# A change to a kernel

A Trainium2 kernel in raw Bass. Each change is traced through the code before it is run; then its result is given, and at the end why.

## The inputs

From the reference program:

~~~python
D_MODEL = 1024
BATCH = 1
SEQ = 256
DEPTH = 2
DEC_BATCH = 1
DEC_SEQ = 256
PAST_LEN = 128
RET_HEADS = 4
RET_HEAD_DIM = 128
RET_WIDTH = RET_HEADS * RET_HEAD_DIM
DIFF_HEADS = 4
DIFF_HEAD_DIM = 64
DIFF_V_DIM = 2 * DIFF_HEAD_DIM
DIFF_WIDTH = DIFF_HEADS * DIFF_V_DIM
MIX_WIDTH = RET_WIDTH + DIFF_WIDTH
IN_COLS = 4 * RET_WIDTH + 3 * DIFF_WIDTH
D_FF = 2816
CHUNK = 128
Q_BLOCK = 128
REL_BUCKETS = 32
REL_MAX_DIST = 128
ROPE_BASE = 10000.0
EPS = 1e-6
kernel_name = "hybrid_retention_diffattn_macaron_encoder"
_drawn_inputs = setup_inputs
def setup_inputs(seed: int = 0) -> dict:
    key = jax.random.key(seed)
    ks = jax.random.split(key, 24)
    f32 = jnp.float32
    nrm = lambda k, s, sc: jax.random.normal(k, s, f32) * sc
    gain = lambda k, s: 1.0 + 0.02 * jax.random.normal(k, s, f32)
    gamma = 1.0 - 2.0 ** (-5.0 - np.arange(RET_HEADS, dtype=np.float32))
    base_logit = jnp.asarray(np.log(gamma / (1.0 - gamma)), f32)
    decay_logit = jnp.broadcast_to(base_logit, (DEPTH, 2, RET_HEADS)) + 0.01 * jax.random.normal(ks[8], (DEPTH, 2, RET_HEADS), f32)
    return {
        "x_prompt": jax.random.normal(ks[0], (BATCH, SEQ, D_MODEL), f32),
        "x_sample": jax.random.normal(ks[1], (DEC_BATCH, DEC_SEQ, D_MODEL), f32),
        "ffn1_norm": gain(ks[2], (DEPTH, D_MODEL)),
        "ffn1_wg": nrm(ks[3], (DEPTH, D_MODEL, D_FF), D_MODEL ** -0.5),
        "ffn1_wu": nrm(ks[4], (DEPTH, D_MODEL, D_FF), D_MODEL ** -0.5),
        "ffn1_wd": nrm(ks[5], (DEPTH, D_FF, D_MODEL), D_FF ** -0.5),
        "mix_norm": gain(ks[6], (DEPTH, D_MODEL)),
        "w_in": nrm(ks[7], (DEPTH, D_MODEL, IN_COLS), D_MODEL ** -0.5),
        "ret_decay_logit": decay_logit,
        "ret_gn_g": gain(ks[9], (DEPTH, RET_WIDTH)),
        "diff_qn_g": gain(ks[10], (DEPTH, 2, DIFF_HEAD_DIM)),
        "diff_kn_g": gain(ks[11], (DEPTH, 2, DIFF_HEAD_DIM)),
        "diff_lambda": nrm(ks[12], (DEPTH, 4, DIFF_HEAD_DIM), 0.1),
        "diff_subln_g": gain(ks[13], (DEPTH, DIFF_V_DIM)),
        "rel_bias_table": nrm(ks[14], (REL_BUCKETS, DIFF_HEADS), 0.1),
        "w_out": nrm(ks[15], (DEPTH, MIX_WIDTH, D_MODEL), MIX_WIDTH ** -0.5),
        "ffn2_norm": gain(ks[16], (DEPTH, D_MODEL)),
        "ffn2_wg": nrm(ks[17], (DEPTH, D_MODEL, D_FF), D_MODEL ** -0.5),
        "ffn2_wu": nrm(ks[18], (DEPTH, D_MODEL, D_FF), D_MODEL ** -0.5),
        "ffn2_wd": nrm(ks[19], (DEPTH, D_FF, D_MODEL), D_FF ** -0.5),
        "final_norm": gain(ks[20], (DEPTH, D_MODEL)),
    }
def setup_inputs(seed=0):
    import zlib
    import numpy as np
    out = dict(_drawn_inputs(seed))
    spreads = {}
    factors = {'ffn1_norm': 3.123,
     'ret_gn_g': 5.029,
     'diff_qn_g': 4.049,
     'diff_kn_g': 4.202,
     'diff_subln_g': 3.411,
     'ffn2_norm': 5.377}
    for name, (base, spread) in spreads.items():
        noise = np.random.default_rng([zlib.crc32(name.encode()), seed]).standard_normal(out[name].shape)
        drawn = base * np.exp(spread * noise) if base else spread * noise
        out[name] = __import__('jax').numpy.asarray(drawn.astype(out[name].dtype))
    for name, factor in factors.items():
        out[name] = (out[name] * factor).astype(out[name].dtype)
    return out
~~~

## The kernel

This version passes the check below. Parts that the changes do not touch are left out, as marked.

~~~python
import math
from contextlib import ExitStack
import numpy as np
import concourse.bass as bass
from concourse import mybir
F32 = mybir.dt.float32
F32R = mybir.dt.float32r
ALU = mybir.AluOpType
ACT = mybir.ActivationFunctionType
AX = mybir.AxisListType
P = 128
DEPTH = 2
SEQ = 256
BATCHES = 2
T = SEQ * BATCHES
D_MODEL = 1024
KD = D_MODEL // P
D_FF = 2816
NF = D_FF // P
CHUNKS = (8, 8, 6)
HEADS = 4
QT = SEQ // P
EPS = 1e-6
WIN = SEQ + P
# ... lines 25 to 27 left out
UT = 8
SLOTS = 4
# ... lines 30 to 32 left out
CLASSIC = 2
FAST = NF - CLASSIC
KH = KD // 2
PAIRED = 2
JS = UT // 2
E_DOWN = 2 * CLASSIC
E_ATT = E_DOWN + KD
E_OUT = E_ATT + PROJ_TILES
E_FFN2 = E_OUT + KD
# ... lines 42 to 47 stand in the diff
for _c in range(len(CHUNKS)):
    BLOCKS += [("t", _c, _i) for _i in range(0 if _c else CLASSIC, CHUNKS[_c])]
    if _c < PAIRED:
        BLOCKS += [("d", _c, _q) for _q in range(KD // 2)]
# ... lines 52 to 58 left out
def down_unit(f, k):
    return E_FFN[f] + E_DOWN + k
RAW_AT, TILES_OF = {}, []
# ... lines 62 to 118 left out
for _name, _n in (("mix_g", KD), ("ffn2_g", KD), ("final_g", KD), ("next_ffn1_g", KD), ("qn_g", 1), ("kn_g", 1),
                  ("subln_g", 1), ("gn_g", HEADS), ("decay", 2 * HEADS), ("lam_init", 1), ("lam_rest", 1)):
    PAR[_name] = slice(_at, _at + _n)
    _at += _n
N_PAR = _at
H_UPDATES = KD * (2 * len(CHUNKS) + 1)
STATS = 1 + 8 + HEADS + HEADS + 1 + 1
DVE_STEPS = 63
EARLY = 6
# ... lines 128 to 133 stand in the diff
    with ExitStack() as ctx:
        def sb(name, shape, dt=F32):
            return ctx.enter_context(nc.sbuf_tensor(name, shape, dt))
        def bank(name, shape):
# ... lines 138 to 143 left out
        a_hi = sb("a_hi", [P, UT, T], F32R)
        a_lo = sb("a_lo", [P, UT, T], F32R)
# ... lines 146 to 148 left out
        acc = sb("acc", [P, T])
        rms = sb("rms", [P, T])
        cs = sb("cs", [P, 2, T])
        bias = sb("bias", [P, HEADS, WIN])
# ... lines 153 to 157 left out
        ones = sb("ones", [P, P])
# ... lines 159 to 162 left out
        eps = sb("eps", [P, 1])
        fin_gain = sb("fin_gain", [P, KD])
# ... lines 165 to 169 left out
        with ExitStack() as ffn_only:
# ... lines 171 to 177 left out
            up = sb_ffn("up", [P, T])
# ... lines 179 to 202 left out
        pool_h = [a_t[:, :, :].rearrange("p a b -> p (a b)"), o_r[:, :]]
# ... lines 204 to 210 left out
        banks = [bank(f"bank{i}", [P, T]) for i in range(2)]
        pair = bank("pair", [P, 2, T])
        banks += [pair[:, 0, :], pair[:, 1, :]] + [bank(f"bank{i}", [P, T]) for i in range(4, 8)]
        banks = [b[:, :] if i not in (2, 3) else b for i, b in enumerate(banks)]
        gate_up = [(banks[0], banks[1]), (banks[2], banks[3])]
        down = [banks[2], banks[3]]
        odd_out, s14 = banks[2], banks[3]
        first_p6 = odd_out[:, 0:SEQ]
        prod = {1: banks[0][:, 0:SEQ], 2: banks[1][:, 0:SEQ], 6: banks[1][:, SEQ:T], 5: banks[4][:, 0:SEQ],
                7: banks[4][:, SEQ:T], 3: banks[5][:, 0:SEQ], 4: banks[5][:, SEQ:T]}
        proj = [banks[0], banks[1], banks[5]] + [banks[(t - 1) % 2] for t in range(3, PROJ_TILES)]
        out_banks = [banks[i] for i in (1, 0, 4, 5, 2, 3, 4, 5)]
        turned, o_diff, stat, o_ret = banks[4], banks[5], banks[6], banks[7]
# ... lines 224 to 229 stand in the diff
        row_dram = nc.dram_tensor("bias_rows", (HEADS, LINE), F32, kind="Internal").ap()
        line_dram = nc.dram_tensor("bias_lines", (HEADS, P, LINE), F32, kind="Internal").ap()
        per_layer = {}
        def signal(name, count):
            handle = sem(name)
            per_layer[id(handle)] = count
            return handle
        def at(signal_, l, n):
            count = per_layer[id(signal_)]
            return l * count + n if count else n
        raw_in = [signal(f"raw_in{s}", 16 * n) for s, n in enumerate(RAW_LOADS)]
        hi_done = signal("hi_done", UNITS)
        lo_done = signal("lo_done", UNITS)
# ... lines 243 to 249 left out
        sq_hi = signal("sq_hi", 4 * HEADS)
        sq_lo = signal("sq_lo", 4 * HEADS)
        lines_done = signal("lines_done", 0)
        lines_ready = signal("lines_ready", 0)
# ... lines 254 to 261 stand in the diff
        sq_done = signal("sq_done", 3 * KD)
        acc_done = signal("acc_done", 3 * KD)
        sq_next_done = signal("sq_next_done", KD)
        acc_next_done = signal("acc_next_done", KD)
# ... lines 266 to 272 left out
        stat_done = signal("stat_done", STATS)
        stat_free = signal("stat_free", STATS)
        rms_ready = signal("rms_ready", 4)
# ... lines 276 to 318 left out
        out_done = signal("out_done", KD * 3)
# ... lines 320 to 350 left out
        out_dma = signal("out_dma", 0)
# ... lines 352 to 359 left out
        def h_update(f, c, k):
            return (f * (len(CHUNKS) + 1) + c) * KD + k
        def down_output(f, k):
            return 2 * f * KD + k
# ... lines 364 to 367 left out
        def raw_block(b, which, half):
            at_ = (2 * which + half) * KH * P
            return raw_of(b)[:, at_:at_ + KH * P]
        def t4_slot(b):
            return FAST_SLOTS[b % 2][0 if first_pair(b) else 2]
# ... lines 373 to 379 stand in the diff
                if E_FFN[f] + E_DOWN <= e < E_FFN[f] + E_ATT:
                    return DOWN_SLOT[(e - E_FFN[f] - E_DOWN) % KD]
            return (e - E_ATT) % SLOTS
# ... lines 383 to 400 left out
        def stat_index(which, i=0):
            order = [("mix", 0)]
            for t in range(STEPS):
                if 1 <= t <= PROJ_TILES and TILES[t - 1][0] in ("dk", "dq"):
                    order.append(("qk", 2 * TILES[t - 1][1] + (TILES[t - 1][0] == "dq")))
                if (hd := at_step(subln_at, HEADS, t)) is not None:
                    order.append(("sub", hd))
                if (hd := at_step(ret_var_at, HEADS, t)) is not None:
                    order.append(("ret", hd))
            order += [("ffn2", 0), ("final", 0)]
            assert len(order) == STATS
            return order.index((which, i))
        block = ctx.enter_context(nc.Block())
        @block.sync
        def _(sp):
            def load(l, key, src, tiles):
                r = RAW_AT[key]
                before = RAW_BEFORE[min(l, 1), key]
                if before:
                    l_ = l + before[0] - min(l, 1)
                    if before[1][0] == "e":
                        sp.wait_ge(lo_done, at(lo_done, l_, before[1][1] + 1))
# ... lines 423 to 431 left out
            def opening():
                sp.dma_start(pr[:, PAR["next_ffn1_g"]], par[DEPTH - 1][:, PAR["next_ffn1_g"]])\
                    .then_inc(first_gain_in, 16)
                for e in range(2 * CLASSIC):
                    load(0, ("e", e), gate_source(0, 0, e // 2, e % 2), UT)
                    if e == 0:
                        for k in range(0, KD, 2):
                            sp.dma_start(h[:, k, :], x[:, k, :]).then_inc(x_in[k], 16)
            def load_ffn(l, f):
# ... lines 441 to 445 left out
                if f == 1:
                    sp.wait_ge(h_ready, at(h_ready, l, len(CHUNKS) * KD + KD))
                for b, (kind, c, n) in enumerate(BLOCKS):
# ... lines 449 to 454 left out
                    if f == 0 and b == CHUNKS[0] - CLASSIC - 1:
                        sp.wait_ge(up_ready, at(up_ready, l, 1))
                        sp.wait_ge(mix_lo_done, at(mix_lo_done, l, 8))
                        if l == 0:
                            sp.wait_ge(lines_done, at(lines_done, 0, 1))
                        sp.dma_start(pr[:, :], par[l]).then_inc(par_in, 16)
                        sp.dma_start(cs[:, :, :], cossin).then_inc(par_in, 16)
                        for half in range(2):
                            sp.dma_start(lam_rows[half], lam_vec[l][:, 0, half * P:(half + 1) * P]).then_inc(par_in, 16)
                        sp.dma_start(o_d[:, 0:WIN], rel[0]).then_inc(par_in, 16)
                        sp.dma_start(o_r[:, 0:WIN], rel[1]).then_inc(par_in, 16)
                        if l == 0:
                            for dst, src in ((ident[:, :], ident_in), (centre[:, :], centre_in)):
                                sp.dma_start(dst, src).then_inc(const_in, 16)
                n = CHUNKS[-1]
                for k in range(KD):
                    load(l, ("e", down_unit(f, k)), down_source(l, f, len(CHUNKS) - 1, k)[:, 0:n * P], n)
            for l in range(DEPTH):
                load_ffn(l, 0)
                for t in range(PROJ_TILES):
                    load(l, ("e", E_ATT + t), w_p[l * PROJ_TILES + t], UT)
# ... lines 476 to 488 stand in the diff
            pool.memset(blocks[:, :], 0.0).then_inc(consts, 1)
            pool.memset(eps[:, :], EPS).then_inc(consts, 1)
            pool.memset(rms[:, :], 1.0).then_inc(consts, 1)
# ... lines 492 to 495 left out
            pool.tensor_copy(ones_r[:, :], ones[:, :]).then_inc(consts_r, 1)
            pool.tensor_copy(blocks_r[:, :], blocks[:, :]).then_inc(consts_r, 1)
            def columns(ap):
# ... lines 499 to 505 stand in the diff
                    ins = pool.tensor_tensor(columns(lo_[:, part, :]), source[:, part.start * P:part.stop * P],
                                             columns(hi[:, part, :]).bitcast(F32), ALU.subtract)
                ins.then_inc(lo_done, 1)
            def lo_gate(l, f, b):
                m = index(f, b)
                pool.wait_ge(g_hi, at(g_hi, l, m + 1))
                hi, lo_ = w_tiles(FAST_SLOTS[b % 2][0])
                pool.tensor_tensor(columns(lo_), raw_tiles(RAW_AT["t", m, 0], UT), columns(hi).bitcast(F32),
# ... lines 514 to 523 left out
            def lo_differences(l, f, b):
                pool.wait_ge(t13_hi, at(t13_hi, l, index(f, b) + 1))
                hi, lo_ = w_tiles(FAST_SLOTS[b % 2][1])
# ... lines 527 to 530 left out
            def lo_b22(l, f, b):
                pool.wait_ge(b22_hi, at(b22_hi, l, index(f, b) + 1))
                hi, lo_ = w_tiles(FAST_SLOTS[b % 2][2], KH, KH)
# ... lines 534 to 565 left out
            def lo_square(l, which, i):
                squares, hi, lo_, n = split_square(which, i)
                pool.wait_ge(sq_hi, at(sq_hi, l, n + 1))
                pool.tensor_tensor(lo_, squares, hi.bitcast(F32), ALU.subtract).then_inc(sq_lo, 1)
            def attention(l):
                for t in range(AHEAD):
                    lo(l, E_ATT + t)
                for t in range(STEPS):
                    if t < PROJ_TILES:
# ... lines 575 to 577 left out
                        lo(l, E_ATT + AHEAD + t)
# ... lines 579 to 581 left out
                        lo_square(l, "ret", hd_n)
                for o in range(AHEAD, KD):
                    lo(l, E_OUT + o)
            for l in range(DEPTH):
# ... lines 586 to 595 stand in the diff
                hi, lo_ = w_tiles(w[0], 1, w[1])
                pe.matmul(out, hi[:, 0, :], m_hi, start=first, stop=False)
                pe.matmul(out, hi[:, 0, :], m_lo, start=False, stop=False)
                return pe.matmul(out, lo_[:, 0, :], m_hi, start=False, stop=last)
            def warm(count):
                for _i in range(count):
                    pe.matmul(stat[:, 0:P], ones[:, :], ones[:, :], start=True, stop=True)
# ... lines 603 to 605 left out
            def fresh_product(l, out, u, s, m_hi, m_lo):
# ... lines 607 to 610 left out
                pe.wait_ge(lo_done, at(lo_done, l, u + 1))
                for k in range(UT):
                    last = pe.matmul(out, w_lo[:, s, k, :], m_hi[:, k, :], start=False, stop=k == UT - 1)
                return last
            def first_two(l, outs, u, n0, done, between=None):
# ... lines 616 to 625 left out
                for s in range(2):
                    pe.wait_ge(lo_done, at(lo_done, l, u + s + 1))
# ... lines 628 to 634 left out
                for s in range(2):
                    for k in range(EARLY, KD):
                        if s == 0:
                            tile(k)
                        last = three(outs[s], (s, k), hg_hi[:, k, :], hg_lo[:, k, :], False, k == KD - 1)
# ... lines 640 to 642 left out
            def first_units():
# ... lines 644 to 678 left out
                for k in range(KD):
                    last = weight_low(1, k, k == KD - 1)
                last.then_inc(gu_done, 1)
            def product(out, s, m_hi, m_lo, tiles, before=None):
                for k in range(tiles):
                    if before:
                        before(k)
                    last = three(out, (s, k), m_hi[:, k, :], m_lo[:, k, :], k == 0, k == tiles - 1)
# ... lines 687 to 696 left out
            def split_statistic(l, weights, which, i):
                _, hi, lo, n = split_square(which, i)
# ... lines 699 to 727 left out
            def fast_product(q, w, half, m_hi, m_lo, ks=range(KH), out=None):
                for k in ks:
                    last = three(prod[q] if out is None else out, (w, KH * half + k), m_hi[:, k, :], m_lo[:, k, :], k == 0, k == KH - 1)
                if ks[-1] == KH - 1:
                    last.then_inc(p_done[q], 1)
            def blocks_of(rows, half):
                tokens = slice(rows * SEQ, (rows + 1) * SEQ)
                ks = slice(half * KH, (half + 1) * KH)
                return hg_hi[:, ks, tokens], hg_lo[:, ks, tokens]
            def gated_of(parity, rows):
                tokens = slice(rows * SEQ, (rows + 1) * SEQ)
                return [t[:, :, :].rearrange("p (j e) t -> p j e t", e=2)[:, :, parity, tokens] for t in (a_hi, a_lo)]
            def operand(kind, q):
# ... lines 741 to 744 left out
                if q in (3, 5):
                    tokens = slice(0, SEQ) if q == 5 else slice(SEQ, T)
# ... lines 747 to 822 left out
            def down_part(l, f, k, ks):
                c, n = len(CHUNKS) - 1, CHUNKS[-1]
                if ks[0] == 0:
                    pe.wait_ge(lo_done, at(lo_done, l, down_unit(f, k) + 1))
                    if k >= 2:
                        pe.wait_ge(h_ready, at(h_ready, l, h_update(f, c, k - 2) + 1))
                pe.wait_ge(a_ready, at(a_ready, l, tile_of(f, c, ks[-1]) + 1))
                for i in ks:
                    last = three(down[k % 2], (DOWN_SLOT[k], i), a_hi[:, i, :], a_lo[:, i, :], i == 0, i == n - 1)
                if ks[-1] == n - 1:
                    last.then_inc(out_done, 1)
            def ffn(l, f):
                classic_tiles(l, f)
                for b in range(NB):
                    if first_pair(b):
                        opening_pair(l, f, b)
                        continue
# ... lines 840 to 845 left out
                    p3(l, f, b)
                n = CHUNKS[-1]
                down_part(l, f, 0, range(0, n - 1))
# ... lines 849 to 856 stand in the diff
                for t in range(STEPS):
                    if t == 0:
                        first_two(l, proj, E_ATT, 1, proj_done)
                    elif t == 1:
                        norm_split_statistic(l, "mix", 0)
                    elif t < PROJ_TILES:
                        s = t % SLOTS
                        pe.wait_ge(lo_done, at(lo_done, l, E_ATT + t + 1))
                        if t >= 3:
                            pe.wait_ge(proj_free, at(proj_free, l, t - 2 if t < 5 else t - 1))
                        last = product(proj[t], s, hg_hi, hg_lo, KD)
                        last.then_inc(proj_done, 1)
# ... lines 869 to 873 left out
                    if (n := at_step(turn_at, N_ITEMS, t)) is not None:
# ... lines 875 to 877 left out
                        for kt in range(QT):
                            for j in range(QT):
                                q0 = (QT - 1 - j) * P
                                last = pe.transpose(turned[:, kt * SEQ + q0:kt * SEQ + q0 + P],
                                                    soft[n % SOFTS][:, 0, j, kt * P:(kt + 1) * P], ident[:, :])
                        last.then_inc(turn_done, 1)
                    if (n := at_step(mixv_at, N_ITEMS, t)) is not None:
# ... lines 885 to 888 left out
                        for kt in range(QT):
                            last = pe.matmul(o_diff[:, b * SEQ:(b + 1) * SEQ], v[:, b * QT + kt, hd_n, :],
                                             a_t[:, kt, :], start=kt == 0, stop=kt == QT - 1)
                        last.then_inc(mixv_done, 1)
                    if (n := at_step(scores_at, N_ITEMS, t)) is not None:
# ... lines 894 to 899 left out
                        for j in range(QT):
                            for half in range(2):
                                rows = slice(half * HALF, (half + 1) * HALF)
                                q0 = b * SEQ + (QT - 1 - j) * P
                                last = pe.matmul(pair[:, half, j * SEQ:(j + 1) * SEQ], q_[rows, q0:q0 + P],
                                                 k_[rows, b * SEQ:(b + 1) * SEQ], start=True, stop=True)
                        last.then_inc(pair_done, 1)
                    if kind in ("dv", "rv"):
# ... lines 908 to 913 left out
                        for tt in range(T // P):
                            value = values[:, tt * P:(tt + 1) * P]
                            last = pe.transpose(o_ret[:, tt * P:(tt + 1) * P], value, ident[:, :])
                        last.then_inc(value_done, 1)
                    if (hd_n := at_step(ret_scores_at, HEADS, t)) is not None:
# ... lines 919 to 921 left out
                        for b in range(2):
                            for j in range(QT):
                                k0 = b * SEQ + (QT - 1 - j) * P
                                last = pe.matmul(pair[:, b, j * SEQ:(j + 1) * SEQ], k_[:, k0:k0 + P],
# ... lines 926 to 931 left out
                    if (hd_n := at_step(ret_mixv_at, HEADS, t)) is not None:
                        pe.wait_ge(pair_free, at(pair_free, l, PAIRS.index(("r", hd_n)) + 1))
                        pe.wait_ge(centred, at(centred, l, hd_n + 1))
                        for b in range(2):
                            for j in range(QT):
                                last = pe.matmul(o_ret[:, b * SEQ:(b + 1) * SEQ], v[:, b * QT + QT - 1 - j, hd_n, :],
                                                 s4[:, b, j * SEQ:(j + 1) * SEQ], start=j == 0, stop=j == QT - 1)
                        last.then_inc(ret_mixv, 1)
# ... lines 940 to 942 left out
            def out_part(l, outs, ks):
                for o in outs:
                    if ks[0] == 0:
                        pe.wait_ge(lo_done, at(lo_done, l, E_OUT + o + 1))
# ... lines 947 to 952 left out
                    for k in ks:
                        if o == outs[0]:
                            pe.wait_ge(mix_ready, at(mix_ready, l, k + 1))
                        last = three(out_banks[o], (o, k), a_hi[:, k, :], a_lo[:, k, :], k == 0, k == KD - 1)
                    if ks[-1] == KD - 1:
                        last.then_inc(out_done, 1)
            def finish_out(l):
                out_part(l, range(4), range(7, 8))
                for o in range(4, KD):
                    if o >= 6:
                        pe.wait_ge(h_ready, at(h_ready, l, len(CHUNKS) * KD + o - 3))
                    last = fresh_product(l, out_banks[o], E_OUT + o, o % SLOTS, a_hi, a_lo)
                    last.then_inc(out_done, 1)
            pe.wait_ge(consts, at(consts, 0, 1))
            warm(WARM_UP)
            pe.wait_ge(consts, at(consts, 0, 6))
            for l in range(DEPTH):
                ffn(l, 0)
# ... lines 971 to 981 stand in the diff
                return ap.rearrange("p a b -> p (a b)")
            def raw_wait(l, key):
                act.wait_ge(raw_in[RAW_AT[key]], at(raw_in[RAW_AT[key]], l, 16 * (RAW_NTH[key] + 1)))
            def split(l, e):
                if e >= UNITS:
                    l, e = l + 1, e - UNITS
# ... lines 988 to 994 stand in the diff
                if b >= 2:
                    act.wait_ge(p_done[product], at(p_done[product], l, index(f, b) - 1))
                elif s in CLASSIC_SLOT:
# ... lines 998 to 1000 left out
            def hi_gate(l, f, b):
# ... lines 1002 to 1004 left out
                act.activation(columns(w_tiles(FAST_SLOTS[b % 2][0])[0]), raw_tiles(RAW_AT["t", m, 0], UT),
                               ACT.Copy).then_inc(g_hi, 1)
            def hi_differences(l, f, b):
# ... lines 1008 to 1010 left out
                hi = columns(w_tiles(FAST_SLOTS[b % 2][1])[0]).rearrange("p (a b) -> p a b", a=2)
                act.activation(hi, both, ACT.Copy).then_inc(t13_hi, 1)
            def hi_b22(l, f, b):
                raw_wait(l, ("t", index(f, b), 1))
                slot_free(l, f, b, 2, 3)
                hi, _ = w_tiles(FAST_SLOTS[b % 2][2], KH, KH)
                act.activation(columns(hi), raw_block(b, 1, 1), ACT.Copy).then_inc(b22_hi, 1)
# ... lines 1018 to 1025 left out
            def hi_t2(l, f, b):
                act.wait_ge(t2_done, at(t2_done, l, index(f, b) + 1))
                slot_free(l, f, b, 2, 6 if after_first_pair(b) else 4)
                act.activation(columns(w_tiles(FAST_SLOTS[b % 2][2], KH)[0]), t_sum, ACT.Copy).then_inc(x_hi, 1)
            def hi_t4(l, f, b):
# ... lines 1031 to 1034 left out
                act.activation(columns(w_tiles(t4_slot(b), KH)[0]), t_sum, ACT.Copy).then_inc(x_hi, 1)
# ... lines 1036 to 1056 left out
            def hi_gated(l, f, c, i):
# ... lines 1058 to 1063 left out
                act.activation(a_hi[:, i, :], gated, ACT.Copy).then_inc(a_hi_done, 1)
            def mix_terms(l, f, r):
                if r:
                    act.wait_ge(mix_lo_done, at(mix_lo_done, l, 8 * f + 2))
                elif f:
                    act.wait_ge(h_ready, at(h_ready, l, len(CHUNKS) * KD + KD))
                else:
                    act.wait_ge(acc_next_done, at(acc_next_done, l, KD if l else KD - 2))
                for k in range(KH):
                    act.activation(mix_sum[k // 2][:, (k % 2) * SEQ:(k % 2 + 1) * SEQ], h[:, KH * r + k, SEQ:T], ACT.Copy,
                                   scale=hg_gain(l, f, KH * r + k)).then_inc(mix_term, 1)
            def mix_high(l, f, r):
                for half in range(2):
                    act.wait_ge(mix_sum_done, at(mix_sum_done, l, 4 * KH * f + KH * r + 2 * half + 2))
                    if r == 3:
                        act.wait_ge(gu_done, at(gu_done, l, 2 * CLASSIC * (f + 1)))
                    act.activation(mixture(r)[0][:, 2 * half:2 * half + 2, :],
                                   mix_sum[half].rearrange("p (a b) -> p a b", a=2), ACT.Copy).then_inc(mix_hi_done, 1)
            def factor_log(l, index, out, scale):
                act.wait_ge(stat_done, at(stat_done, l, index + 1))
                act.activation(out, stat, ACT.Ln, bias=eps[:, 0:1], scale=scale).then_inc(stat_free, 1)
            def factor_exp(l, index, out, done):
                act.wait_ge(stat_free, at(stat_free, l, index + 1))
                act.activation(out, out, ACT.Exp, scale=-0.5).then_inc(done, 1)
# ... lines 1088 to 1100 stand in the diff
                squares, hi, _, n = split_square(which, i)
                act.wait_ge(done, at(done, l, i + 1))
                act.activation(hi, squares, ACT.Copy).then_inc(sq_hi, 1)
            def norm_high(l, n):
                if n < 3:
                    act.wait_ge(acc_done, at(acc_done, l, (n + 1) * KD))
# ... lines 1107 to 1110 left out
            def prepare(l, norm, k, gain, h_count):
                act.wait_ge(h_ready, at(h_ready, l, h_count + k + 1))
                act.activation(hg_hi[:, k, :], h[:, k, :], ACT.Copy, scale=par_at(gain, k)).then_inc(hg_hi_done, 1)
                square(l, norm, k)
# ... lines 1115 to 1122 stand in the diff
                if l == DEPTH - 1:
                    if k in POOL_SCALED:
                        act.activation(pool_h[k], h[:, k, :], ACT.Copy, scale=fin_gain[:, k:k + 1]).then_inc(gained, 1)
                    return
                act.activation(hg_hi[:, k, :], h[:, k, :], ACT.Copy, scale=next_gain[:, k:k + 1])\
                    .then_inc(hg_hi_done, 1)
                if k >= 2:
                    act.wait_ge(acc_next_done, at(acc_next_done, l, KD + k - 1))
                act.activation(next_sq[k % 2], h[:, k, :], ACT.Square, scale=par_at("final_g", k))\
                    .then_inc(sq_next_done, 1)
            def bias_step(step):
# ... lines 1134 to 1140 left out
                else:
# ... lines 1142 to 1144 left out
                    act.dma_start(bias[:, :, :], skew).then_inc(bias_in, 16)
            def opening_tiles(l, f):
# ... lines 1147 to 1153 left out
                if l and f == 0:
                    act.wait_ge(out_done, at(out_done, l - 1, down_output(1, 5) + 1))
# ... lines 1156 to 1217 left out
            def block_slot(l, f, b):
# ... lines 1219 to 1249 left out
                else:
# ... lines 1251 to 1255 left out
                    split(l, down_unit(f, 3))
            def ffn(l, f):
# ... lines 1258 to 1260 left out
                c, n = len(CHUNKS) - 1, CHUNKS[-1]
                silu(l, f, c, n - 1)
                hi_gated(l, f, c, n - 1)
                act.preload_act_table_set("natural_log_exp_and_others")
                act.wait_ge(p_done[7], at(p_done[7], l, index(f, NB)))
# ... lines 1266 to 1271 stand in the diff
                    if f == 0:
                        prepare(l, 0, k, "mix_g", h_update(f, c, 0))
                    else:
                        prepare_next(l, k, h_update(f, c, 0))
                    if k in (3, 4):
                        act.wait_ge(out_done, at(out_done, l, down_output(f, k) + 1))
                        split(l, down_unit(f, k + 3))
                    if k >= 5:
                        e = E_FFN[f] + E_ATT + k - 5
                        act.wait_ge(out_done, at(out_done, l, down_output(f, k - 5) + 1))
                        split(l, e)
                        if k == KD - 1 and f == 0:
                            act.wait_ge(out_done, at(out_done, l, down_output(f, 6) + 1))
                            split(l, e + 1)
            def layer_functions(l, part):
                if part == 0:
                    act.wait_ge(log_exp, at(log_exp, l, 1))
                    act.activation(lg[:, 2, :], lg[:, 1, :], ACT.Exp, scale=-1.0).then_inc(log_done, 1)
                    act.wait_ge(log_exp, at(log_exp, l, 2))
                    act.activation(lam[:, 0:2], lam[:, 0:2], ACT.Exp).then_inc(log_done, 1)
                elif part == 2:
                    for i in range(HEADS):
                        act.wait_ge(decay_arg, at(decay_arg, l, i + 1))
                        act.activation(decay[:, i, :], decay[:, i, :], ACT.Exp).then_inc(decay_exp, 1)
            def attention(l):
# ... lines 1297 to 1299 left out
                for t in range(STEPS):
# ... lines 1301 to 1358 left out
                    if (hd_n := at_step(ret_mixv_at, HEADS, t)) is not None:
                        act.wait_ge(ret_mixv, at(ret_mixv, l, hd_n + 1))
                        act.wait_ge(sq_lo, at(sq_lo, l, SQUARES.index(("ret", hd_n))))
                        act.activation(s3[:, 1, :], o_ret, ACT.Square).then_inc(ret_sq, 1)
# ... lines 1363 to 1375 left out
            for k in range(KD):
# ... lines 1377 to 1380 left out
                act.activation(first_sq[k % 4], h[:, k, :], ACT.Square).then_inc(sq_next_done, 1)
            act.wait_ge(consts, at(consts, 0, 6))
            for l in range(DEPTH):
                ffn(l, 0)
                attention(l)
                for k in range(KD):
                    if k >= 4:
                        prepare(l, 1, k, "ffn2_g", len(CHUNKS) * KD)
                    act.wait_ge(out_done, at(out_done, l, KD + k + 1))
                    split(l, E_OUT + AHEAD + k)
# ... lines 1391 to 1397 stand in the diff
            def norm(f):
                return rms[:, :] if f else acc[:, :]
            def next_step(l):
# ... lines 1401 to 1404 left out
            def lo_part(l, norm, k, gain):
                dve.wait_ge(hg_hi_done, at(hg_hi_done, l, norm * KD + k + 1))
# ... lines 1407 to 1409 left out
            def add_square(l, norm, k):
                dve.wait_ge(sq_done, at(sq_done, l, norm * KD + k + 1))
                if k == 0:
                    dve.tensor_copy(acc[:, :], norm_sq[0]).then_inc(acc_done, 1)
                else:
                    dve.wait_ge(acc_done, at(acc_done, l, norm * KD + k))
                    total = norm_total if k == KD - 1 else acc[:, :]
                    dve.tensor_tensor(total, norm_sq[k % 2], acc[:, :], ALU.add).then_inc(acc_done, 1)
# ... lines 1418 to 1430 left out
            def add_output(l, count, k, product, half):
                dve.wait_ge(out_done, at(out_done, l, count + 1))
                dve.scalar_tensor_tensor(out=h[:, k, :], in0=product, scalar=half, in1=h[:, k, :], op0=ALU.mult,
                                         op1=ALU.add).then_inc(h_ready, 1)
            def scale_h(l, k):
                dve.scalar_tensor_tensor(out=h[:, k, :], in0=h[:, k, :], scalar=fin_gain[:, k:k + 1], in1=rms[:, :],
                                         op0=ALU.mult, op1=ALU.mult).then_inc(scaled, 1)
# ... lines 1438 to 1449 left out
            def mix_low(l, f, r):
                for half in range(2):
                    dve.wait_ge(mix_hi_done, at(mix_hi_done, l, 8 * f + 2 * r + half + 1))
                    hi, lo_ = mixture(r)
# ... lines 1454 to 1481 left out
            def lo_t(l, f, b, which):
                dve.wait_ge(x_hi, at(x_hi, l, 2 * index(f, b) + which + 1))
                hi, lo_ = w_tiles(t4_slot(b) if which else FAST_SLOTS[b % 2][2], KH)
# ... lines 1485 to 1532 left out
            def fast_mult(l, f, b):
                m = index(f, b)
                _, c, i = BLOCKS[b]
# ... lines 1536 to 1568 left out
            def pair_outputs(l, f, b):
                m = index(f, b)
                _, c, q = BLOCKS[b]
# ... lines 1572 to 1684 left out
            def ffn(l, f):
                opening_tiles(l, f)
                for b in range(NB):
                    block_slot(l, f, b)
                c, n = len(CHUNKS) - 1, CHUNKS[-1]
                fast_gate(l, f, NB - 1)
                fast_mult(l, f, NB - 1)
# ... lines 1692 to 1709 stand in the diff
                if part == 0:
                    dve.wait_ge(par_in, at(par_in, l, 16 * 6))
                    dve.tensor_tensor(next_gain[:, :], pr[:, PAR["final_g"]], pr[:, PAR["next_ffn1_g"]], ALU.mult)\
                        .then_inc(dve_step, 1)
                    dve.wait_ge(dve_step, next_step(l))
                    if l:
                        dve.wait_ge(scaled, at(scaled, l - 1, KD))
                    dve.tensor_copy(fin_gain[:, :], pr[:, PAR["final_g"]]).then_inc(dve_step, 1)
# ... lines 1718 to 1733 left out
                elif part == 1:
                    dve.wait_ge(log_done, at(log_done, l, 1))
                    dve.tensor_scalar(s_, z, 2.0, None, ALU.add).then_inc(dve_step, 1)
# ... lines 1737 to 1859 left out
            def take_over(l, t):
# ... lines 1861 to 1863 left out
                if kind in ("rk", "rq"):
# ... lines 1865 to 1873 left out
                    dve.tensor_tensor(dst, dst, cross, ALU.add).then_inc(rot_ready, 1)
# ... lines 1875 to 1885 left out
                dve.tensor_tensor(dst, source, rms[:, :], ALU.mult).then_inc(proj_free, 1)
# ... lines 1887 to 1891 left out
            for l in range(DEPTH):
# ... lines 1893 to 1895 left out
                for k in range(KD):
                    add_output(l, KD + k, k, out_banks[k], 1.0)
                    lo_part(l, 2, k, par_at("ffn2_g", k))
# ... lines 1899 to 1909 stand in the diff
    nf = np.maximum(n, 1).astype(np.float32)
    large = max_exact + (np.log(nf / np.float32(max_exact)) / np.float32(math.log(max_dist / max_exact))
                         * np.float32(half - max_exact)).astype(np.int32)
    return (rel > 0) * half + np.where(n < max_exact, n, np.minimum(large, half - 1))
# ... lines 1914 to 1976 left out
~~~

## The check

Each version is built for the chip and then run in the instruction-level simulator with its race detector on. The run must end, and the outputs must be finite and agree with the reference within bounds. A version can fail by a data race, a semaphore race, a deadlock, NaN or inf, wrong values, a read of memory that it has not written, or a refusal by the build. The simulator fills memory that was never written with NaN and refuses most reads of bytes that still belong to an earlier tile. The race detector takes semaphore waits and drains, with what follows from them, as order. Queue order serves between TensorE's matmuls and transposes, except in the row-tile case below; on another engine it does not order a compute instruction's write after an earlier compute instruction's read, whatever the distance. It also counts as data races, when nothing orders them, two engines on one PSUM bank and 32-partition quadrant, reads included; two matmuls from different row tiles of one tiling mode into one bank and quadrant; and two Pool instructions in which different Q7 cores both read or both write the same 16 partitions, the cores being counted from each operand's start partition. A wait on an engine's compute instruction covers its earlier compute instructions. Most reads of SBUF or PSUM bytes last written under another tensor's name are refused, padding included.

## Change 1, to the kernel above

~~~diff
--- before.py
+++ after.py
@@ -42,6 +42,9 @@
 E_FFN = (0, E_FFN2)
 UNITS = E_FFN2 + E_ATT
 DOWN_SLOT = (0, 1, 2, 3, 4, 5, 3, 4)
+LAST_DOWN_SLOT = (0, 1, 2, 3, 4, 5, 0, 1)
+WHOLE = KD // 2
+HALVED = KD - WHOLE
 FAST_SLOTS = ((0, 1, 2), (3, 4, 5))
 CLASSIC_SLOT = (0, 1, 2, 5)
 BLOCKS = []
@@ -128,6 +131,7 @@
 WARM_UP = 16
 POOL_SCALED = (0, 1)
 OUT_ORDER = (2, 3, 0, 4, 5, 1, 6, 7)
+LATE_ON_ACT = (3, 4, 1, 7)
 DECAYS_SCALED_AT = HEADS
 BIAS_BLOCKS = [BLOCKS.index(_b) for _b in (("d", 0, 0), ("d", 0, 3), ("d", 1, 3))]
 def build(nc, x, w_gu, w_dn, w_p, w_o, par, lam_vec, table, one_hot, cossin, rel, ident_in, centre_in, y):
@@ -224,6 +228,7 @@
         gated, t_sum = banks[6], banks[7]
         norm_sq = [banks[6], banks[7]]
         next_sq = [banks[4], banks[5]]
+        half_banks = [[banks[0], banks[1]], [banks[4], banks[5]]]
         norm_total = norm_sq[(KD - 1) % 2]
         first_sq = [banks[4], banks[5], banks[7], banks[3]]
         mix_sum = [banks[4], banks[5]]
@@ -254,8 +259,16 @@
         par_in = signal("par_in", 16 * 6)
         h_ready = signal("h_ready", H_UPDATES)
         scaled = signal("scaled", KD)
+        half_out = signal("half_out", 0)
+        half_h = signal("half_h", 0)
+        half_sq = signal("half_sq", 0)
+        half_acc = signal("half_acc", 0)
+        half_stat = signal("half_stat", 0)
+        half_log = signal("half_log", 0)
+        half_factor = signal("half_factor", 0)
+        half_copied = signal("half_copied", 0)
+        half_scaled = signal("half_scaled", 0)
         gained = signal("gained", 0)
-        rms_copied = signal("rms_copied", 0)
         pool_scaled = signal("pool_scaled", 0)
         hg_hi_done = signal("hg_hi_done", 3 * KD)
         hg_ready = signal("hg_ready", 3 * KD)
@@ -373,7 +386,14 @@
         def w_tiles(s, n=UT, at_=0):
             hi, lo = (w_hi[:, s], w_lo[:, s]) if s < SLOTS else (w_hi_x[:, s - SLOTS], w_lo_x[:, s - SLOTS])
             return hi[:, at_:at_ + n, :], lo[:, at_:at_ + n, :]
-        def simple_slot(e):
+        def half_tokens(half):
+            return slice(half * SEQ, (half + 1) * SEQ)
+        def half_product(half, k):
+            at_ = k - WHOLE
+            return half_banks[half][at_ // 2][:, (at_ % 2) * SEQ:(at_ % 2 + 1) * SEQ]
+        def simple_slot(l, e):
+            if l == DEPTH - 1 and E_FFN[1] + E_DOWN <= e < E_FFN[1] + E_ATT:
+                return LAST_DOWN_SLOT[e - E_FFN[1] - E_DOWN]
             for f in range(2):
                 if E_FFN[f] <= e < E_FFN[f] + E_DOWN:
                     return CLASSIC_SLOT[e - E_FFN[f]]
@@ -476,13 +496,17 @@
                 for o in range(KD):
                     load(l, ("e", E_OUT + o), w_o[l * KD + o], UT)
                 load_ffn(l, 1)
-            for k in OUT_ORDER:
-                if k in POOL_SCALED:
-                    sp.wait_ge(pool_scaled, at(pool_scaled, 0, k + 1))
-                else:
-                    sp.wait_ge(scaled, at(scaled, DEPTH - 1, k + 1 - len(POOL_SCALED)))
-                sp.dma_start(y[:, k, :], h[:, k, :]).then_inc(out_dma, 16)
-            sp.wait_ge(out_dma, at(out_dma, 0, 16 * KD))
+            for half in range(2):
+                tokens = half_tokens(half)
+                for k in OUT_ORDER:
+                    if half and k in LATE_ON_ACT:
+                        continue
+                    if k in POOL_SCALED:
+                        sp.wait_ge(pool_scaled, at(pool_scaled, 0, len(POOL_SCALED) * half + k + 1))
+                    else:
+                        sp.wait_ge(half_scaled, at(half_scaled, 0, (KD - len(POOL_SCALED)) * half + k + 1 - len(POOL_SCALED)))
+                    sp.dma_start(y[:, k, tokens], h[:, k, tokens]).then_inc(out_dma, 16)
+            sp.wait_ge(out_dma, at(out_dma, 0, 16 * 2 * KD))
         @block.gpsimd
         def _(pool):
             pool.memset(ones[:, :], 1.0 / D_MODEL).then_inc(consts, 1)
@@ -499,7 +523,7 @@
                 return ap.rearrange("p a b -> p (a b)")
             def lo(l, e):
                 pool.wait_ge(hi_done, at(hi_done, l, e + 1))
-                hi, lo_ = w_tiles(simple_slot(e), TILES_OF[e])
+                hi, lo_ = w_tiles(simple_slot(l, e), TILES_OF[e])
                 source = raw_tiles(RAW_AT["e", e], TILES_OF[e])
                 half = TILES_OF[e] // 2
                 for part in (slice(0, half), slice(half, TILES_OF[e])):
@@ -586,10 +610,13 @@
                 ffn(l, 0)
                 attention(l)
                 ffn(l, 1)
-            for k in POOL_SCALED:
-                pool.wait_ge(gained, at(gained, 0, k + 1))
-                pool.wait_ge(rms_copied, at(rms_copied, 0, 1))
-                pool.tensor_tensor(h[:, k, :], pool_h[k], rms[:, :], ALU.mult).then_inc(pool_scaled, 1)
+            for half in range(2):
+                tokens = half_tokens(half)
+                for k in POOL_SCALED:
+                    pool.wait_ge(gained, at(gained, 0, k + 1))
+                    pool.wait_ge(half_copied, at(half_copied, 0, half + 1))
+                    pool.tensor_tensor(h[:, k, tokens], pool_h[k][:, tokens], rms[:, tokens], ALU.mult)\
+                        .then_inc(pool_scaled, 1)
         @block.tensor
         def _(pe):
             def three(out, w, m_hi, m_lo, first, last):
@@ -849,8 +876,23 @@
                 down_part(l, f, 1, range(0, n - 1))
                 down_part(l, f, 0, range(n - 1, n))
                 down_part(l, f, 1, range(n - 1, n))
-                for k in range(2, KD):
+                for k in range(2, WHOLE if l + f == DEPTH else KD):
                     down_part(l, f, k, range(0, n))
+            def half_down(half, k):
+                l, f, n = DEPTH - 1, 1, CHUNKS[-1]
+                tokens = half_tokens(half)
+                if half == 0:
+                    pe.wait_ge(lo_done, at(lo_done, l, down_unit(f, k) + 1))
+                for i in range(n):
+                    last = three(half_product(half, k), (LAST_DOWN_SLOT[k], i), a_hi[:, i, tokens], a_lo[:, i, tokens],
+                                 i == 0, i == n - 1)
+                last.then_inc(half_out, 1)
+            def half_statistic(half):
+                tokens = half_tokens(half)
+                pe.wait_ge(half_acc, at(half_acc, 0, (HALVED - 1) * (half + 1)))
+                pe.matmul(stat[:, tokens], ones[:, :], acc[:, tokens], start=True, stop=False)
+                pe.wait_ge(half_sq, at(half_sq, 0, HALVED * (half + 1)))
+                pe.matmul(stat[:, tokens], ones[:, :], up[:, tokens], start=False, stop=True).then_inc(half_stat, 1)
             def attention(l):
                 pe.wait_ge(const_in, at(const_in, 0, 16 * 2))
                 pe.wait_ge(consts_r, at(consts_r, 0, 2))
@@ -971,11 +1013,14 @@
                 attention(l)
                 finish_out(l)
                 ffn(l, 1)
-            pe.wait_ge(acc_done, at(acc_done, l, 3 * KD - 1))
-            pe.wait_ge(stat_free, at(stat_free, l, stat_index("final")))
-            pe.matmul(stat, ones[:, :], acc[:, :], start=True, stop=False)
-            pe.wait_ge(sq_done, at(sq_done, l, 3 * KD))
-            pe.matmul(stat, ones[:, :], up[:, :], start=False, stop=True).then_inc(stat_done, 1)
+            for k in range(WHOLE, KD):
+                half_down(0, k)
+            half_down(1, WHOLE)
+            pe.wait_ge(stat_free, at(stat_free, DEPTH - 1, stat_index("final")))
+            half_statistic(0)
+            for k in range(WHOLE + 1, KD):
+                half_down(1, k)
+            half_statistic(1)
         @block.scalar
         def _(act):
             def columns(ap):
@@ -988,7 +1033,7 @@
                 if l == DEPTH:
                     return
                 raw_wait(l, ("e", e))
-                hi, _ = w_tiles(simple_slot(e), TILES_OF[e])
+                hi, _ = w_tiles(simple_slot(l, e), TILES_OF[e])
                 act.activation(columns(hi), raw_tiles(RAW_AT["e", e], TILES_OF[e]), ACT.Copy).then_inc(hi_done, 1)
             def slot_free(l, f, b, part, product):
                 s = FAST_SLOTS[b % 2][part]
@@ -1088,13 +1133,43 @@
             def factor(l, index, out, scale, done):
                 factor_log(l, index, out, scale)
                 factor_exp(l, index, out, done)
-            def last_factor():
-                l, index = DEPTH - 1, stat_index("final")
-                act.wait_ge(stat_done, at(stat_done, l, index + 1))
-                act.activation(rms[:, :], stat, ACT.Ln, bias=eps[:, 0:1]).then_inc(stat_free, 1)
-                act.wait_ge(stat_free, at(stat_free, l, index + 1))
-                act.activation(stat, rms[:, :], ACT.Exp, scale=-0.5).then_inc(rms_ready, 1)
-                act.activation(rms[:, :], rms[:, :], ACT.Exp, scale=-0.5).then_inc(rms_copied, 1)
+            def half_last_factor(half):
+                tokens = half_tokens(half)
+                act.wait_ge(half_stat, at(half_stat, 0, half + 1))
+                act.activation(rms[:, tokens], stat[:, tokens], ACT.Ln, bias=eps[:, 0:1]).then_inc(half_log, 1)
+                act.wait_ge(half_log, at(half_log, 0, half + 1))
+                act.activation(stat[:, tokens], rms[:, tokens], ACT.Exp, scale=-0.5).then_inc(half_factor, 1)
+                act.activation(rms[:, tokens], rms[:, tokens], ACT.Exp, scale=-0.5).then_inc(half_copied, 1)
+            def half_square(half, k):
+                tokens = half_tokens(half)
+                act.wait_ge(half_h, at(half_h, 0, HALVED * half + k - WHOLE + 1))
+                if half == 0 and k < WHOLE + 2:
+                    act.wait_ge(acc_done, at(acc_done, DEPTH - 1, 2 * KD + k - 1))
+                elif WHOLE + 2 <= k < KD - 1:
+                    act.wait_ge(half_acc, at(half_acc, 0, (HALVED - 1) * half + k - WHOLE - 1))
+                out = up if k == KD - 1 else norm_sq[k % 2]
+                act.activation(out[:, tokens], h[:, k, tokens], ACT.Square).then_inc(half_sq, 1)
+            def last_outputs(l, f):
+                c = len(CHUNKS) - 1
+                for k in range(WHOLE):
+                    prepare_next(l, k, h_update(f, c, 0))
+                    if k in (1, 2):
+                        act.wait_ge(out_done, at(out_done, l, down_output(f, k - 1) + 1))
+                        split(l, down_unit(f, k + 5))
+                for k in range(WHOLE, KD):
+                    half_square(0, k)
+                half_square(1, WHOLE)
+                half_last_factor(0)
+                for k in range(WHOLE + 1, KD):
+                    half_square(1, k)
+                half_last_factor(1)
+                tokens = half_tokens(1)
+                for k in LATE_ON_ACT:
+                    if k in POOL_SCALED:
+                        act.wait_ge(pool_scaled, at(pool_scaled, 0, len(POOL_SCALED) + k + 1))
+                    else:
+                        act.wait_ge(half_scaled, at(half_scaled, 0, KD - len(POOL_SCALED) + k + 1 - len(POOL_SCALED)))
+                    act.dma_start(y[:, k, tokens], h[:, k, tokens]).then_inc(out_dma, 16)
             def par_at(name, k):
                 return pr[:, PAR[name].start + k:PAR[name].start + k + 1]
             def hi_square(l, which, i, done):
@@ -1115,8 +1190,7 @@
             def square(l, norm, k):
                 if k >= 2:
                     act.wait_ge(acc_done, at(acc_done, l, norm * KD + k - 1))
-                out = up[:, :] if (l, norm, k) == (DEPTH - 1, 2, KD - 1) else norm_sq[k % 2]
-                act.activation(out, h[:, k, :], ACT.Square).then_inc(sq_done, 1)
+                act.activation(norm_sq[k % 2], h[:, k, :], ACT.Square).then_inc(sq_done, 1)
             def prepare_next(l, k, h_count):
                 act.wait_ge(h_ready, at(h_ready, l, h_count + k + 1))
                 square(l, 2, k)
@@ -1266,6 +1340,9 @@
                 split(l, down_unit(f, 4))
                 act.wait_ge(p_done[3], at(p_done[3], l, index(f, NB)))
                 split(l, down_unit(f, 5))
+                if l + f == DEPTH:
+                    last_outputs(l, f)
+                    return
                 if f == 0:
                     act.wait_ge(par_in, at(par_in, l, 16 * 6))
                 for k in range(KD):
@@ -1391,7 +1468,6 @@
                     if k < 4:
                         prepare(l, 1, k, "ffn2_g", len(CHUNKS) * KD)
                 ffn(l, 1)
-            last_factor()
         @block.vector
         def _(dve):
             steps = [0]
@@ -1692,18 +1768,56 @@
                 lo_gated(l, f, c, n - 1)
                 if f == 0:
                     dve.wait_ge(par_in, at(par_in, l, 16 * 6))
-                for k in range(KD):
+                for k in range(WHOLE if l + f == DEPTH else KD):
                     add_output(l, down_output(f, k), k, down[k % 2], 0.5)
                     if f == 0:
                         lo_part(l, 1, k, par_at("mix_g", k))
                         add_square(l, 0, k)
                     else:
-                        if l < DEPTH - 1 or k < KD - 1:
-                            add_square(l, 2, k)
+                        add_square(l, 2, k)
                         if l == DEPTH - 1:
                             continue
                         lo_part(l, 3, k, next_gain[:, k:k + 1])
                         add_next_square(l, KD, k, next_sq)
+            def half_add(half, k):
+                tokens = half_tokens(half)
+                dve.wait_ge(half_out, at(half_out, 0, HALVED * half + k - WHOLE + 1))
+                dve.scalar_tensor_tensor(out=h[:, k, tokens], in0=half_product(half, k), scalar=0.5, in1=h[:, k, tokens],
+                                         op0=ALU.mult, op1=ALU.add).then_inc(half_h, 1)
+            def half_add_square(half, k):
+                tokens = half_tokens(half)
+                dve.wait_ge(half_sq, at(half_sq, 0, HALVED * half + k - WHOLE + 1))
+                if k == WHOLE:
+                    dve.wait_ge(acc_done, at(acc_done, DEPTH - 1, 2 * KD + WHOLE))
+                else:
+                    dve.wait_ge(half_acc, at(half_acc, 0, (HALVED - 1) * half + k - WHOLE))
+                dve.tensor_tensor(acc[:, tokens], norm_sq[k % 2][:, tokens], acc[:, tokens], ALU.add).then_inc(half_acc, 1)
+            def half_scale(half, k):
+                tokens = half_tokens(half)
+                if k == len(POOL_SCALED):
+                    dve.wait_ge(half_factor, at(half_factor, 0, half + 1))
+                dve.scalar_tensor_tensor(out=h[:, k, tokens], in0=h[:, k, tokens], scalar=fin_gain[:, k:k + 1],
+                                         in1=stat[:, tokens], op0=ALU.mult, op1=ALU.mult).then_inc(half_scaled, 1)
+            def last_halves():
+                for k in range(WHOLE, KD):
+                    half_add(0, k)
+                    if k < KD - 1:
+                        half_add_square(0, k)
+                half_add(1, 4)
+                half_add_square(1, 4)
+                half_add(1, 5)
+                half_scale(0, 2)
+                half_add_square(1, 5)
+                half_scale(0, 3)
+                half_scale(0, 4)
+                half_add(1, 6)
+                half_scale(0, 5)
+                half_add_square(1, 6)
+                half_scale(0, 6)
+                half_add(1, 7)
+                half_scale(0, 7)
+                for k in range(len(POOL_SCALED), KD):
+                    half_scale(1, k)
             def layer_functions(l, part, heads=()):
                 logit = pr[:, PAR["decay"]]
                 neg, mag, z, s_, p_, q_, t_, log_gamma = (lg[:, i, :] for i in range(8))
@@ -1899,11 +2013,7 @@
                     add_square(l, 1, k)
                 ffn(l, 1)
                 assert steps[0] == DVE_STEPS, steps[0]
-            dve.wait_ge(rms_ready, at(rms_ready, DEPTH - 1, 4))
-            for k in range(KD):
-                if k not in POOL_SCALED:
-                    dve.scalar_tensor_tensor(out=h[:, k, :], in0=h[:, k, :], scalar=fin_gain[:, k:k + 1], in1=stat,
-                                             op0=ALU.mult, op1=ALU.mult).then_inc(scaled, 1)
+            last_halves()
 def bucket_of(rel):
     half, max_exact, max_dist = 16, 8, 128
     n = np.abs(rel)
~~~

### Trace

1. Hunks in order.
- Constants: `LAST_DOWN_SLOT = (0,1,2,3,4,5,0,1)`, `WHOLE = 4`, `HALVED = 4`, `LATE_ON_ACT = (3,4,1,7)`.
- `half_banks`: half 0 uses banks 0 and 1, half 1 uses banks 4 and 5.
- Nine new `half_*` semaphores with per-layer count 0; `rms_copied` removed.
- `half_tokens`, `half_product`, and `simple_slot(l, e)` with the new slot map for the last down units.
- SP: output DMAs per half; half 1 skips k in `LATE_ON_ACT`; final wait 256.
- Pool: `lo` uses the new slots; scaling of k = 0, 1 per half.
- PE: the last FFN's `down_part` stops at k = 3; `half_down` and `half_statistic` replace the final statistic.
- ACT: `split` slots; `half_last_factor`, `half_square`, `last_outputs`, four DMAs; `square` no longer writes `up`; `last_factor()` removed.
- DVE: whole loop to k = 3; `half_add`, `half_add_square`, `half_scale`, `last_halves`.

2. Slots. `l + f == DEPTH` holds only for l = 1, f = 1. Units 0 to 5 keep slots 0 to 5. Units 6 and 7 now overwrite slots 0 and 1, read by `down_part` k = 0 and 1 through `DOWN_SLOT[k]`, which agrees with the new map for k ≤ 3. In `last_outputs`, k = 1 waits `out_done` ≥ `down_output(1,0)+1` = 17 and splits unit 6; k = 2 waits 18 and splits unit 7. PE raises 17 at the end of `down_part` k = 0 and 18 at k = 1, so the readers are done. Pool's `lo` follows `hi_done`. The split order stays 4, 5, 6, 7, so the counts hold.

3. Cycle through the splits? `prepare_next(k=1)` needs `h_ready` from `add_output` k = 1, which needs `out_done` 18, independent of units 6 and 7. `half_down(0,6)` waits on `lo_done` later. No cycle.

4. `half_product`: k = 4, 5 go to columns 0:256 and 256:512 of the half's first bank; k = 6, 7 to the second bank. Two groups share one bank, one after the other. The Trainium skill page "PSUM — Partial Sum Buffer" states that a first matmul clears written-bits over the bank but keeps the data, so k = 4's finished sum survives k = 5's start. Values are safe.

5. Are TensorE and VectorE kept apart on that bank? PE runs:
- `half_down(0,4)`: 18 matmuls into `banks[0][:, 0:256]`, then `last.then_inc(half_out, 1)` gives 1.
- `half_down(0,5)`: its only wait is `pe.wait_ge(lo_done, ... down_unit(f, k) + 1)`, then 18 matmuls into `banks[0][:, 256:512]`.

DVE runs `half_add(0,4)`: `dve.wait_ge(half_out, ...)` with 4·0 + 4 − 4 + 1 = 1, then reads `half_product(0,4)` in bank 0, all 128 partitions. The read is released when k = 4 finishes and is not ordered after k = 5's writes, which only `half_out` ≥ 2 would cover.

6. The other direction: does `lo_done` for unit 5 follow `half_add(0,4)`? Unit 5 is split by ACT after `p_done[3]`, before `last_outputs`, and Pool's `lo` waits only on `hi_done`. Nothing in that chain involves `half_h`. `half_down` has no wait on `half_h` at all. The PE write of bank 0 columns 256:512 and the DVE read of bank 0 columns 0:256 are unordered. The same skill page warns that a different address in the same bank and quadrant still collides, and the check counts two engines on one bank and quadrant as a data race. This is a race on every schedule, since no semaphore edge exists either way.

7. The pattern repeats. `half_add(0,6)` waits 3 and reads bank 1 while `half_down(0,7)` writes bank 1. Unit 7's split came from `out_done` 18, earlier than any `half_h`. For half 1, `half_add(1,4)` waits 5 and reads bank 4. PE issues `half_statistic(0)` before `half_down(1,5)`; it waits `half_acc` ≥ 3 and `half_sq` ≥ 4, which cover DVE only up to `half_add(0,7)`, so `half_add(1,4)` stays unordered with the bank 4 write. `half_add(1,6)` against `half_down(1,7)` in bank 5 is unordered too.

8. Bank 6 holds `stat`, `gated` and `norm_sq[0]`. `half_square(0,4)` and `(0,6)` write bank 6 columns 0:256; `half_statistic(0)` waits `half_acc` ≥ 3, after DVE's read for k = 6, which closes half 0. But ACT's `half_square(1,4)` is the fifth `half_sq` increment and writes bank 6 columns 256:512, while PE waits only for `half_sq` ≥ 4 and `half_acc` ≥ 3. That write and DVE's `half_add_square(1,4)` read are unordered with PE's statistic write to bank 6. A further bank conflict, later than step 6.

9. More on bank 6: `half_scale(0,k)` reads `stat[:, 0:256]` on DVE while ACT's `half_square(1,6)` writes columns 256:512 after `half_h` ≥ 7 and `half_acc` ≥ 4. `half_h` 7 comes from `half_add(1,6)`, which covers scales 2 to 4; `half_scale(0,5)` comes after it and is unordered with that ACT write. Another conflict.

10. Deadlock check. `half_h` counts 1 to 4 for half 0 and 5 to 8 for half 1; `half_sq` likewise; `half_acc` 1 to 3 and 4 to 6. `half_square(0,4)` waits `acc_done` 19, `(0,5)` waits 20, and the DVE loop reaches 16 + 4 = 20. `half_add_square` at k = 4 waits 20. `half_scale(0,2)` needs `half_factor` 1, from ACT after `half_square(1,4)` (needs `half_h` 5, issued earlier on DVE) and `half_stat` 1. `half_add(1,5)` precedes it and needs `half_out` 6, after `half_statistic(0)`, whose waits are met by then. `half_statistic(1)` waits `half_acc` 6 and `half_sq` 8, both reachable. No cycle.

11. `stat_free` at `stat_index("final")` = 18 is the count after the ffn2 statistic, the same wait as before the change, and it is reached without `last_factor`.

12. DMA counts: SP issues 8 + 4, ACT issues 4, total 16 × 16 = 256 = `16 * 2 * KD`. `half_scaled` for half 1, k = 3: SP's formula 6 + 3 + 1 − 2 = 8, ACT's 6 + 3 + 1 − 2 = 8, and DVE gives k = 2 the value 7 and k = 3 the value 8. `pool_scaled` for half 1, k = 1 is 4 in both. Consistent.

13. Operands: `half_add` has one PSUM input, `half_scale` one (`stat`), `half_add_square` one. Pool touches only `h`, `pool_h` and `rms`, all SBUF. `up[:, tokens]` is written by `half_square(half,7)` before PE reads it at `half_sq` 4 or 8. No new SBUF or PSUM space. The earlier readers of banks 0, 1, 4 and 5 in the block phase are left out.

14. Weighing. Build, counts and values show no fault in the printed lines. Several bank conflicts have no ordering edge; the first met is DVE's `half_add(0,4)` reading bank 0 while `half_down(0,5)` writes the same bank, followed by bank 1, then banks 6, 4 and 5. The forecast is a data race reported as a PSUM bank conflict.

Verdict before the run: it fails with a data race (chance of passing: 4 in 100).

### Result

The version failed with a data race.

~~~text
PsumBankConflict: PSUM bank conflict (core 0): DVE READ(bank0) and the earlier PE WRITE(bank0) both use PSUM bank 0, partitions 0-31, and nothing orders them: the earlier instruction is PE instruction #12446 and engine DVE is only synchronized with PE instructions through #12428.
Prior Instruction I-17117 :  PE Matmult out=[dt.float32@bank0_set+256:[[512, 128], [1, 256]]] in=[dt.float32r@a_hi_set+2560:[[4096, 128], [1, 256]], dt.float32r@w_lo_x_set+1664:[[2048, 128], [1, 128]]] start_tensor_calc=False stop_tensor_calc=True tile_size=(128, 128) tile_position=(0, 0)  update:S[half_out]++1
Current Instruction I-26927 : DVE TensorScalarPtr wait:S[half_out]>=1 out=[dt.float32@h_set+2048:[[4096, 128], [1, 256]]] in=[dt.float32@bank0_set:[[512, 128], [1, 256]], 0.5, dt.float32@h_set+2048:[[4096, 128], [1, 256]]] op0=AluOpType.mult reverse0=False op1=AluOpType.add reverse1=False apply_transpose=False is_tensor_scalar_addr=False is_scalar_tensor_tensor=True is_tensor_tensor_scan=False negate_second_output=False  update:S[half_h]++1
~~~

## Trying a fix

Step 5 found it: I-17117, PE #12446, ends `half_down(0, 5)` in bank 0 at column 256; I-26927 is `half_add(0, 4)`, whose `half_out` ≥ 1 covers PE only through #12428. Steps 7 to 9 name its repeats; products and statistics need banks apart.

~~~diff
--- before.py
+++ after.py
@@ -229,5 +229,6 @@
         norm_sq = [banks[6], banks[7]]
         next_sq = [banks[4], banks[5]]
-        half_banks = [[banks[0], banks[1]], [banks[4], banks[5]]]
+        half_banks = [[banks[0], banks[1], banks[4], banks[5]], [banks[2], banks[0], banks[1], banks[4]]]
+        half_stats = [banks[3], banks[5]]
         norm_total = norm_sq[(KD - 1) % 2]
         first_sq = [banks[4], banks[5], banks[7], banks[3]]
@@ -390,6 +391,5 @@
             return slice(half * SEQ, (half + 1) * SEQ)
         def half_product(half, k):
-            at_ = k - WHOLE
-            return half_banks[half][at_ // 2][:, (at_ % 2) * SEQ:(at_ % 2 + 1) * SEQ]
+            return half_banks[half][k - WHOLE][:, 0:SEQ]
         def simple_slot(l, e):
             if l == DEPTH - 1 and E_FFN[1] + E_DOWN <= e < E_FFN[1] + E_ATT:
@@ -891,7 +891,7 @@
                 tokens = half_tokens(half)
                 pe.wait_ge(half_acc, at(half_acc, 0, (HALVED - 1) * (half + 1)))
-                pe.matmul(stat[:, tokens], ones[:, :], acc[:, tokens], start=True, stop=False)
+                pe.matmul(half_stats[half][:, tokens], ones[:, :], acc[:, tokens], start=True, stop=False)
                 pe.wait_ge(half_sq, at(half_sq, 0, HALVED * (half + 1)))
-                pe.matmul(stat[:, tokens], ones[:, :], up[:, tokens], start=False, stop=True).then_inc(half_stat, 1)
+                pe.matmul(half_stats[half][:, tokens], ones[:, :], up[:, tokens], start=False, stop=True).then_inc(half_stat, 1)
             def attention(l):
                 pe.wait_ge(const_in, at(const_in, 0, 16 * 2))
@@ -1137,7 +1137,7 @@
                 tokens = half_tokens(half)
                 act.wait_ge(half_stat, at(half_stat, 0, half + 1))
-                act.activation(rms[:, tokens], stat[:, tokens], ACT.Ln, bias=eps[:, 0:1]).then_inc(half_log, 1)
+                act.activation(rms[:, tokens], half_stats[half][:, tokens], ACT.Ln, bias=eps[:, 0:1]).then_inc(half_log, 1)
                 act.wait_ge(half_log, at(half_log, 0, half + 1))
-                act.activation(stat[:, tokens], rms[:, tokens], ACT.Exp, scale=-0.5).then_inc(half_factor, 1)
+                act.activation(half_stats[half][:, tokens], rms[:, tokens], ACT.Exp, scale=-0.5).then_inc(half_factor, 1)
                 act.activation(rms[:, tokens], rms[:, tokens], ACT.Exp, scale=-0.5).then_inc(half_copied, 1)
             def half_square(half, k):
@@ -1798,5 +1798,5 @@
                     dve.wait_ge(half_factor, at(half_factor, 0, half + 1))
                 dve.scalar_tensor_tensor(out=h[:, k, tokens], in0=h[:, k, tokens], scalar=fin_gain[:, k:k + 1],
-                                         in1=stat[:, tokens], op0=ALU.mult, op1=ALU.mult).then_inc(half_scaled, 1)
+                                         in1=half_stats[half][:, tokens], op0=ALU.mult, op1=ALU.mult).then_inc(half_scaled, 1)
             def last_halves():
                 for k in range(WHOLE, KD):
~~~

The first five products get separate banks. Bank 2 is free because unit 7's `lo_done` follows `h_ready` for k = 2. `half_statistic(0)` waits for `half_acc` 3 and `half_sq` 4, covering every half-0 add before banks 0, 1, 4 and 5 are reused. Statistics in banks 3 and 5 leave 6 and 7 to squares. No count changes. Left-out block-phase readers and an unseen second fault remain the risk; passing is likely. Chance of passing: 82 in 100.

The patched version passed the check.

The pass confirms the fault and, taken together, the repair, which was not run on a chip. It cures: each product and its neighbours now lie in separate banks, no wait is added, and both halves keep their overlap. Bank 2's safety rests on a chain through unit 7's `split` and `lo_done`, so a change to that order may need an explicit wait. The moves of `half_stats` were not tested alone.

## Why change 1 failed

The deciding rule is in the Trainium skill, "PSUM — Partial Sum Buffer": two engines must be ordered per bank and quadrant, even on disjoint columns. On a chip an overlap raises a collision error and the read can return wrong data (not run).

Before the change, `down[k % 2]` alternated two banks, and `down_part` waited for `h_ready` of k − 2 before it wrote a bank again.

The trace in hindsight. Steps 5 and 6 decided it and hold: the pair of instructions and the group of 18 matmuls are those of the message.

The conflicts of steps 7 to 9 were not reported, since the run stopped at bank 0, and their order in step 14 is not run. The patched version removes all of them in the printed lines: consecutive products lie in different banks, and the two statistics have left bank 6. The result settles that the build succeeds. Step 11 rested on left-out lines for the `stat_free` count, and step 13 left the earlier users of banks 0, 1, 4 and 5 open; the patched version still uses those banks and passed.

To carry over. When a change packs consecutive matmul groups into different columns of one PSUM bank, check that the engine reading the first group is ordered by a semaphore against TensorE's writes of the next group. The same holds for any two engines on one bank and quadrant, reads and writes alike: disjoint columns give no protection.
